# Two-layer hybrid backbone with Fourier, windowed attention, convolution and differential-attention branches

A Trainium2 kernel in raw Bass, and a series of changes to it. Each change is traced through the code, then its result is given.

A Python plan lists the steps of two layers, and each engine but SyncE, which walks the plan's list of raw tiles, walks that list and emits its own share of the steps. SyncE streams weight tiles into a ring of four raw buffers; ScalarE and VectorE split each tile, except those of the `mod` steps, into `w_hi` and `w_lo`, and TensorE projects with three products into four rotating PSUM banks of `work_ps`. A bank passes from TensorE to its reader through `bank_full` and back through `bank_free`. Root-mean-square factors go from VectorE's `ms` through a GPSIMD `pow` into `rms`, numbered by a running root index. Order between engines comes from explicit semaphores: `tick` counts a semaphore's increments and records the latest target in `last`, which `settle()` waits for.

## The inputs

The reference program's inputs, by name, type and shape:

~~~text
x: float32 [1, 256, 1024]
c: float32 [1, 1024]
ctx: float32 [1, 256, 1024]
c_ctx: float32 [1024]
norm_g: float32 [2, 1024]
w_mod: float32 [2, 1024, 3072]
b_mod: float32 [2, 3072]
w_in: float32 [2, 1024, 9728]
q_norm_b: float32 [2, 64]
k_norm_b: float32 [2, 64]
sink_b: float32 [2, 8]
conv_w: float32 [2, 3, 384]
q_norm_d: float32 [2, 64]
k_norm_d: float32 [2, 64]
lam_q1: float32 [2, 64]
lam_k1: float32 [2, 64]
lam_q2: float32 [2, 64]
lam_k2: float32 [2, 64]
subln_d: float32 [2, 128]
w_o_a: float32 [2, 384, 1024]
w_o_b: float32 [2, 512, 1024]
w_o_c: float32 [2, 384, 1024]
w_o_d: float32 [2, 512, 1024]
w_out: float32 [2, 1024, 1024]
~~~

## The kernel

This version passes the check below. Parts that the changes do not touch are left out, as marked.

~~~python
import math
from contextlib import ExitStack
import numpy as np
import concourse.bass as bass
from concourse import mybir
F32 = mybir.dt.float32
F32R = mybir.dt.float32r
ALU = mybir.AluOpType
ACT = mybir.ActivationFunctionType
AX = mybir.AxisListType
P = 128
D = 1024
KD = D // P
SEQ = 256
CTX = 256
TOK = SEQ + CTX
DEPTH = 2
GRID_W = 64
HD = 64
FW, SW, KV, CW, DW = 384, 512, 128, 384, 512
WINDOW = 128
EPS = 1e-6
SCALE = HD ** -0.5
MASKED = -1e30
BIG = 2.0 ** 64
_NAMES = ("a_x", "b_q", "b_k", "b_v", "c_x", "c_b", "c_c", "d_q", "d_k", "d_v",
          "z_a", "z_b", "z_c", "z_d", "m_g")
_WIDTHS = (FW, SW, KV, KV, CW, CW, CW, DW, DW, DW, FW, SW, CW, DW, 4 * D)
COL = dict(zip(_NAMES, np.cumsum((0,) + _WIDTHS[:-1]).tolist()))
RAW = 4
HL = 4
BANKS = 4
V_NORM, V_BMOD, V_CONV, V_SUBLN, V_C, V_CC, V_ROWS = 0, 16, 64, 82, 84, 92, 100
KINDS = ("b_q", "b_k", "d_q", "d_k")
def lam_init(layer):
    return 0.8 - 0.6 * math.exp(-0.3 * layer)
class Step:
    def __init__(self, kind, layer, kw):
        self.kind, self.layer = kind, layer
        self.tiles = []
        self.mods = []
        self.uses = []
        self.__dict__.update(kw)
class Plan:
    def __init__(self):
        self.steps, self.raw, self.split_raw, self.last_use = [], [], [], []
        self.uses = self.groups = self.qk = self.roots = self.z = self.gates = self.mod_tiles = 0
    def add(self, kind, layer, sources=(), mods=(), uses=1, **kw):
        s = Step(kind, layer, kw)
        s.uses = list(range(self.uses, self.uses + uses))
        self.uses += uses
        s.first_tile = len(self.split_raw)
        for i, src in enumerate(mods):
            s.mods.append(len(self.raw))
            last = i == len(mods) - 1
            self.raw.append((src, None, ("use", s.uses[0]) if last else ("tile", self.mod_tiles + 1)))
            self.mod_tiles += not last
        for i, src in enumerate(sources):
            s.tiles.append(len(self.split_raw))
            self.split_raw.append(len(self.raw))
            self.raw.append((src, s.tiles[-1], None))
            self.last_use.append(s.uses[i] if kind == "conv" else s.uses[-1])
        self.steps.append(s)
        return s
    def look_ahead(self):
        barrier = len(self.raw) + RAW
        for s in reversed(self.steps):
            s.ahead = min(s.first_tile + HL, sum(n < barrier for n in self.split_raw))
            if s.mods:
                barrier = s.mods[0] + RAW
    def attention(self, branch, layer):
        after = self.uses
        groups = []
# ... lines 74 to 90 left out
def make_plan():
    p = Plan()
    turn_use = {}
    def w_in(layer, col):
        return ("w_in", layer, col, KD)
    def merge_phase(layer, branch, index, periods):
        n_g = p.z
        merges = []
        for j in range(KD):
# ... lines 100 to 114 left out
            merges.append(m.uses[0])
    def tokens(layer, name, w, src, toks, waiting):
        s = p.add("tokens", layer, src, uses=len(toks), name=name, w=w, toks=toks, qk=p.qk,
                  root=p.roots)
        if name != "d_v":
            p.qk += len(toks)
            p.roots += len(toks)
        for t in waiting:
            p.add("turn_qk", layer, **t)
        if name == "d_v":
            return []
        return [dict(name=name, w=w, t=t, q=s.qk + i) for i, t in enumerate(toks)]
# ... lines 127 to 131 left out
    for layer in range(DEPTH):
# ... lines 133 to 136 left out
        for name in ("d_q", "d_k", "d_v"):
            toks = list(range(4 if both or name != "d_q" else 2))
            for w in range(2):
                c0 = COL[name] + 2 * P * w
                waiting = tokens(layer, name, w, [w_in(layer, c0), w_in(layer, c0 + P)], toks, waiting)
        for i in range(3):
            p.add("conv", layer, [w_in(layer, COL[x] + i * P) for x in ("c_x", "c_c", "c_b", "z_c")],
# ... lines 144 to 149 left out
        for w in range(3):
# ... lines 151 to 153 left out
            else:
                src = [w_in(layer, COL["b_k"]), w_in(layer, COL["b_v"])]
            waiting = tokens(layer, "b_q" if w < 2 else "b_k", w, src, toks, waiting)
        for i in range(4):
            p.add("silu", layer, [w_in(layer, COL["z_d"] + i * P)], i=i, z=p.z)
# ... lines 159 to 195 left out
def hybrid_backbone(nc, a, c, out):
    plan = make_plan()
    steps = plan.steps
    with ExitStack() as ctx:
        def sb(name, shape, dt=F32):
            return ctx.enter_context(nc.sbuf_tensor(name, shape, dt))
        def sem(name):
            return ctx.enter_context(nc.semaphore(name))
# ... lines 204 to 256 left out
        score_ps = ctx.enter_context(nc.psum_tensor("score_ps", [P, 4, TOK], F32))
        work_ps = ctx.enter_context(nc.psum_tensor("work_ps", [P, BANKS, TOK], F32))
# ... lines 259 to 278 left out
        rms_ready = sem("rms_ready")
        diag_ready = sem("diag_ready")
        mod_ready = sem("mod_ready")
        scaled = sem("scaled")
        modulated = sem("modulated")
        h_hi_ready = sem("h_hi_ready")
        h_lo_ready = sem("h_lo_ready")
        sq_ready = sem("sq_ready")
        qn_ready = sem("qn_ready")
        scores_done = sem("scores_done")
        negmax_ready = sem("negmax_ready")
        exp_done = sem("exp_done")
        prob_ready = sem("prob_ready")
        o_clamped = sem("o_clamped")
        o_normed = sem("o_normed")
        tanh_ready = sem("tanh_ready")
        gated = sem("gated")
        g_hi_ready = sem("g_hi_ready")
        g_lo_ready = sem("g_lo_ready")
        mixed_ready = sem("mixed_ready")
# ... lines 299 to 301 left out
        def full(eng, use):
            eng.wait_ge(bank_full[use % BANKS], use // BANKS + 1)
        def moved(eng, use):
            eng.wait_ge(bank_free[use % BANKS], use // BANKS + 1)
        def all_moved(eng, upto):
            for use in range(max(0, upto - BANKS), upto):
                moved(eng, use)
        def bank(use):
            return work_ps[:, use % BANKS]
        def streams(layer):
            return 2 if layer == 0 else 1
        def wide(s):
            return slice(SEQ * s, SEQ * (s + 1))
        def source(src):
            name, layer, col, kt = src
            w = a["w_in" if name == "heads" else name][layer].rearrange("(k p) n -> p k n", p=P)
            if name == "heads":
                return [(w[:, :, col:col + HD], 0, HD), (w[:, :, col + 4 * HD:col + 5 * HD], HD, HD)]
            return [(w[:, :, col:col + P], 0, P)]
# ... lines 321 to 324 left out
        def raw_wait(eng, n):
            eng.wait_ge(raw_landed[n % RAW], landed_at[n])
# ... lines 327 to 330 left out
        def _(sp):
            for t in range(4):
                src = a["x"][0] if t < 2 else a["ctx"][0]
                sp.dma_start(x_in[:, t], src[(t % 2) * P:(t % 2 + 1) * P, :]).then_inc(x_landed, 16)
            for n, (src, m, _) in enumerate(plan.raw):
                if n >= RAW:
                    _, m_old, read = plan.raw[n - RAW]
                    if m_old is not None:
                        sp.wait_ge(lo_ready, m_old + 1)
                    elif read[0] == "use":
                        full(sp, read[1])
                    else:
                        sp.wait_ge(mod_read, read[1])
                if n in dft_before:
                    full(sp, dft_before[n])
                    sp.dma_start(dft_seq, c["dft_seq"]).then_inc(dft_landed, 16)
                for ap, c0, w in source(src):
                    sp.dma_start(w_raw[:, n % RAW, 0:src[3], c0:c0 + w], ap).then_inc(raw_landed[n % RAW], 16)
            for i in range(4):
                sp.wait_ge(row_out, i + 1)
                t, half = i // 2, i % 2
                sp.dma_start(out[0, t * P:(t + 1) * P, half * 512:(half + 1) * 512], prob[:, i]).then_inc(stored, 16)
            sp.wait_ge(stored, 64)
        @block.gpsimd
        def _(pool):
            nc.gpsimd.memset(minus_half[:], -0.5).then_inc(half_set, 1)
            pool.wait_ge(half_set, 1)
            for s in steps:
                if s.kind not in ("norm", "tokens", "d_norm") or (s.kind == "tokens" and s.name == "d_v"):
                    continue
                for i in range(1 if s.kind == "norm" else len(s.uses)):
                    r = s.root + i
                    n = 2 if s.kind == "tokens" and s.name == "b_k" else 4
                    pool.wait_ge(ms_ready, r + 1)
                    nc.gpsimd.tensor_tensor(rms[:, r % 2, 0:n], ms[:, r % 2, 0:n], minus_half[:, 0:n],
                                            ALU.pow).then_inc(rms_ready, 1)
        @block.tensor
        def _(pe):
            def claim(use):
                if use >= BANKS:
                    moved(pe, use - BANKS)
            def done(ins, use):
                ins.then_inc(bank_full[use % BANKS], 1)
            def project(use, out_ap, tiles, hi, lo, cols, kt, weights_move=False, h_wait=None):
                claim(use)
                for k in range(kt):
                    if h_wait is not None:
                        pe.wait_ge(h_lo_ready, h_wait + k + 1)
                    for i, (wp, hp) in enumerate(((w_hi, hi), (w_hi, lo), (w_lo, hi))):
# ... lines 380 to 389 left out
            for s in steps:
                L, u = s.layer, s.uses
                W = SEQ * streams(L)
                if s.tiles and s.kind != "conv":
                    pe.wait_ge(lo_ready, s.tiles[-1] + 1)
                if s.kind == "rows":
                    pe.wait_ge(rows_landed, 16 * 19)
# ... lines 397 to 411 left out
                elif s.kind == "mod":
                    pe.wait_ge(sil_ready, 1)
                    claim(u[0])
                    for i, n in enumerate(s.mods):
# ... lines 416 to 422 left out
                elif s.kind == "norm":
                    pe.wait_ge(squares, KD * (L + 1))
                    claim(u[0])
                    for t in range(4):
# ... lines 427 to 430 left out
                    claim(u[1])
                    pe.wait_ge(diag_ready, L + 1)
                    for t in range(4):
                        last = nc.tensor.matmul(bank(u[1])[:, t * P:(t + 1) * P], ones[:], diag[:, t],
                                                start=True, stop=True)
                    done(last, u[1])
                elif s.kind in ("tokens", "fourier_in"):
                    n = P * len(s.tiles)
                    for t, use in enumerate(u):
                        wait = 2 * KD * L if first_h[L] else None
                        first_h[L] = False
                        project(use, bank(use)[:, 0:n], s.tiles, h_hi, h_lo, slice(t * P, (t + 1) * P),
# ... lines 443 to 455 left out
                elif s.kind == "merge":
                    pe.wait_ge(g_lo_ready, s.n_g)
                    project(u[0], bank(u[0])[:, 0:W], s.tiles, g_hi, g_lo, slice(0, W), s.kt)
                elif s.kind == "out":
                    project(u[0], bank(u[0])[:, 0:W], s.tiles, h_hi, h_lo, slice(0, W), KD,
                            h_wait=2 * KD * L + KD if s.j == 0 else None)
                elif s.kind == "score":
                    if s.g:
# ... lines 464 to 505 left out
                elif s.kind == "d_norm":
                    for t, use in enumerate(u):
                        claim(use)
                        pe.wait_ge(o_normed, (4 if L else 0) + t + 1)
                        for i in range(4):
                            last = nc.tensor.transpose(bank(use)[:, i * P:(i + 1) * P],
# ... lines 512 to 530 left out
                elif s.kind == "turn_out":
                    all_moved(pe, s.after)
                    claim(u[0])
                    for i in range(4):
                        last = nc.tensor.transpose(bank(u[0])[:, i * P:(i + 1) * P],
                                                   xT[:, 4 * s.half + i, s.t * P:(s.t + 1) * P], ident[:])
                    done(last, u[0])
        @block.scalar
        def _(act):
            counts, last = {}, []
            def tick(ins, signal):
                counts[id(signal)] = counts.get(id(signal), 0) + 1
                ins.then_inc(signal, 1)
                last[:] = [signal, counts[id(signal)]]
            def free(ins, use):
                ins.then_inc(bank_free[use % BANKS], 1)
                last[:] = [bank_free[use % BANKS], use // BANKS + 1]
            def settle():
                if last:
                    act.wait_ge(*last)
            split = [0]
            def split_hi(upto):
                while split[0] < min(upto, len(plan.split_raw)):
                    m = split[0]
                    n = plan.split_raw[m]
                    kt = plan.raw[n][0][3]
                    raw_wait(act, n)
                    if m >= HL:
                        full(act, plan.last_use[m - HL])
                    tick(nc.scalar.activation(w_hi[:, m % HL, 0:kt], w_raw[:, n % RAW, 0:kt], ACT.Copy), hi_ready)
                    split[0] += 1
# ... lines 562 to 571 left out
            for i, name in enumerate(("q_norm_b", "k_norm_b", "q_norm_d", "k_norm_d")):
                for L in range(DEPTH):
                    c0 = (L * 4 + i) * HD
                    loads.append((row[:, c0:c0 + HD], a[name][L:L + 1, :]))
            for i, name in enumerate(("lam_q1", "lam_k1", "lam_q2", "lam_k2")):
                loads.append((lam_rows[:, i], a[name].rearrange("(o l) e -> o l e", o=1)))
            for ap, src in loads:
                act.dma_start(ap, src).then_inc(rows_landed, 16)
            def z_gate(s, use):
                W = SEQ * streams(s.layer)
                all_moved(act, s.uses[0])
                full(act, use)
                tick(nc.scalar.activation(th[:, 0:W], bank(use)[:, 0:W], ACT.Tanh, scale=0.5), tanh_ready)
                act.wait_ge(gated, s.z + 1)
                tick(nc.scalar.activation(g_hi[:, s.i, 0:W], tC[:, 0:W], ACT.Copy), g_hi_ready)
            for s in steps:
                L, u = s.layer, s.uses
                settle()
                W = SEQ * streams(L)
                split_hi(s.ahead)
                if s.kind == "rows":
                    act.wait_ge(lam_sums, 1)
                    tick(nc.scalar.activation(lam_tmp[:, 4:8], lam_tmp[:, 0:4], ACT.Exp), lam_exp)
                    act.wait_ge(vec_ready, 1)
                    tick(nc.scalar.activation(c_th[:], vec[:, V_C:V_C + 16], ACT.Tanh, scale=0.5), c_tanh)
                elif s.kind == "turn_x":
                    full(act, u[0])
                    free(nc.scalar.activation(xT[:, s.k], bank(u[0]), ACT.Copy), u[0])
                elif s.kind == "norm":
                    for k in range(KD):
                        if L == 0:
                            all_moved(act, s.after)
                        else:
                            moved(act, s.x_uses[k])
                        tick(nc.scalar.activation(sq_x[:, k], xT[:, k], ACT.Square), squares)
                    act.wait_ge(mod_ready, L + 1)
                    for k in range(KD):
                        act.wait_ge(scaled, KD * L + k + 1)
                        for st in range(2):
                            tick(nc.scalar.activation(mixed[:, k, wide(st)], mixed[:, k, wide(st)], ACT.Identity,
                                                 scale=amp[:, k, st:st + 1],
                                                 bias=modv[:, k, st:st + 1]), modulated)
                        act.wait_ge(modulated, 2 * (KD * L + k + 1))
                        tick(nc.scalar.activation(h_hi[:, k], mixed[:, k], ACT.Copy), h_hi_ready)
                elif s.kind == "tokens":
                    for i, (use, t) in enumerate(zip(u, s.toks)):
                        full(act, use)
                        if s.name == "d_v":
                            free(nc.scalar.activation(v_tok[:, t, s.w * 256:(s.w + 1) * 256],
                                                      bank(use)[:, 0:256], ACT.Copy), use)
                            continue
                        if s.name == "b_k":
                            nc.scalar.activation(v_tok[:, t, 0:P], bank(use)[:, P:2 * P], ACT.Copy)
                        n = P if s.name == "b_k" else 256
                        act.wait_ge(ms_ready, s.root + i)
                        tick(nc.scalar.activation(sq[:, 0:n], bank(use)[:, 0:n], ACT.Square), sq_ready)
                elif s.kind == "turn_qk":
                    full(act, u[0])
                    tok = slice(s.t * P, (s.t + 1) * P)
                    if s.name == "b_k":
                        free(nc.scalar.activation(kT[:, 0, tok], bank(u[0])[:, 0:P], ACT.Copy), u[0])
                    else:
                        to = (kT if s.name == "d_k" else qT)[:, 2 * s.w:2 * s.w + 2, tok]
                        free(nc.scalar.activation(to, bank(u[0])[:, 0:256].rearrange("p (a t) -> p a t", a=2),
                                                  ACT.Copy), u[0])
                elif s.kind == "conv":
                    full(act, u[0])
                    if s.before is not None:
                        moved(act, s.before)
                    free(nc.scalar.activation(conv_x[:, 0:W], bank(u[0])[:, 0:W], ACT.Copy), u[0])
# ... lines 642 to 670 left out
                elif s.kind == "weigh":
                    full(act, u[0])
                    if s.branch == "b":
                        free(nc.scalar.activation(y[:, s.part, wide(s.stream)], bank(u[0])[:, 0:256], ACT.Copy), u[0])
                    else:
                        free(nc.scalar.activation(
                            o_d[:, 2 * s.stream:2 * s.stream + 2, s.part * P:(s.part + 1) * P],
                            bank(u[0])[:, 0:256].rearrange("p (t e) -> p t e", t=2), ACT.Copy), u[0])
                elif s.kind == "d_norm":
                    all_moved(act, u[0])
                    for t in range(len(u)):
                        act.wait_ge(ms_ready, s.root + t)
                        act.wait_ge(o_clamped, (4 if L else 0) + t + 1)
                        tick(nc.scalar.activation(sq, (tB, tC)[t % 2][:], ACT.Square, scale=1.0 / BIG ** 0.5), sq_ready)
                    for t, use in enumerate(u):
                        full(act, use)
                        free(nc.scalar.activation(y[:, :, t * P:(t + 1) * P],
                                                  bank(use).rearrange("p (i q) -> p i q", i=4),
                                                  ACT.Copy, scale=sub_g[:, L:L + 1]), use)
                elif s.kind == "fourier_in":
                    for t, use in enumerate(u):
                        full(act, use)
                        free(nc.scalar.activation(u_a[:, t, s.i * P:(s.i + 1) * P], bank(use)[:, 0:P], ACT.Copy), use)
                elif s.kind == "fourier_seq":
                    full(act, u[0])
                    free(nc.scalar.activation(f_seq[:, 3 * s.stream + s.i], bank(u[0]), ACT.Copy), u[0])
                elif s.kind == "fourier_dim":
                    full(act, u[0])
# ... lines 699 to 708 left out
        def _(dve):
            counts, last = {}, []
            def tick(ins, signal):
                counts[id(signal)] = counts.get(id(signal), 0) + 1
                ins.then_inc(signal, 1)
                last[:] = [signal, counts[id(signal)]]
            def free(ins, use):
                ins.then_inc(bank_free[use % BANKS], 1)
                last[:] = [bank_free[use % BANKS], use // BANKS + 1]
            def settle():
                if last:
                    dve.wait_ge(*last)
            def link(ins):
                tick(ins, dve_own)
                settle()
            split = [0]
            def split_lo(upto):
                while split[0] < min(upto, len(plan.split_raw)):
                    m = split[0]
                    n = plan.split_raw[m]
                    kt = plan.raw[n][0][3]
                    dve.wait_ge(hi_ready, m + 1)
                    tick(nc.vector.tensor_tensor(w_lo[:, m % HL, 0:kt], w_raw[:, n % RAW, 0:kt],
                                            w_hi[:, m % HL, 0:kt].bitcast(F32), ALU.subtract), lo_ready)
                    split[0] += 1
            def h_lo_part(k, count, W):
                dve.wait_ge(h_hi_ready, count)
                tick(nc.vector.tensor_tensor(h_lo[:, k, 0:W], mixed[:, k, 0:W], h_hi[:, k, 0:W].bitcast(F32),
                                        ALU.subtract), h_lo_ready)
            def z_gate(s, use, y_ap):
                W = SEQ * streams(s.layer)
                dve.wait_ge(tanh_ready, s.z + 1)
                ins = nc.vector.scalar_tensor_tensor(tB[:, 0:W], th[:, 0:W], 1.0, bank(use)[:, 0:W], ALU.add, ALU.mult)
                free(ins, use)
                moved(dve, use)
                tick(nc.vector.tensor_tensor(tC[:, 0:W], tB[:, 0:W], y_ap, ALU.mult), gated)
                dve.wait_ge(g_hi_ready, s.z + 1)
                tick(nc.vector.tensor_tensor(g_lo[:, s.i, 0:W], tC[:, 0:W], g_hi[:, s.i, 0:W].bitcast(F32),
                                        ALU.subtract), g_lo_ready)
# ... lines 748 to 771 left out
            for s in steps:
                L, u = s.layer, s.uses
                settle()
                S = streams(L)
                W = SEQ * S
# ... lines 777 to 779 left out
                if s.kind == "rows":
# ... lines 781 to 786 left out
                    tick(nc.vector.tensor_reduce(lam_tmp[:, 0:4], tA[0:1, 0:256].rearrange("p (g e) -> p g e", g=4),
                                            AX.X, ALU.add), lam_sums)
                    dve.wait_ge(lam_exp, 1)
                    link(nc.vector.tensor_tensor(lam_tmp[:, 0:2], lam_tmp[:, 6:8], lam_tmp[:, 4:6], ALU.subtract))
                    for layer in range(DEPTH):
                        ins = nc.vector.tensor_scalar(row[:, 528 + layer:529 + layer], lam_tmp[:, layer:layer + 1],
                                                      -lam_init(layer), None, ALU.add)
                    tick(ins, lam_ready)
                    full(dve, u[0])
                    free(nc.vector.tensor_copy(vec[:], bank(u[0])[:, 0:V_ROWS]), u[0])
                    full(dve, u[1])
                    free(nc.vector.tensor_copy(gains[:].rearrange("p l k e -> p (l k e)"), bank(u[1])), u[1])
                    full(dve, u[2])
                    free(nc.vector.tensor_copy(tail[:], bank(u[2])[:, 0:18]), u[2])
                    moved(dve, u[0])
                    for layer in range(DEPTH):
                        tick(nc.vector.tensor_scalar(sub_g[:, layer:layer + 1], vec[:, V_SUBLN + layer:V_SUBLN + layer + 1],
                                                1.0 - lam_init(layer), None, ALU.mult), vec_ready)
                    dve.wait_ge(c_tanh, 1)
                    tick(nc.vector.scalar_tensor_tensor(sil[:].rearrange("p k s -> p s k"),
                                                   c_th[:].rearrange("p (s k) -> p s k", s=2), 1.0,
                                                   vec[:, V_C:V_C + 16].rearrange("p (s k) -> p s k", s=2),
                                                   ALU.add, ALU.mult), sil_ready)
                elif s.kind == "mod":
                    full(dve, u[0])
                    bias = vec[:, V_BMOD + 24 * L + s.j0:V_BMOD + 24 * L + s.j0 + s.n]
                    ins = nc.vector.scalar_tensor_tensor(
                        modv[:, s.j0:s.j0 + s.n, :], bank(u[0])[:, 0:2 * s.n].rearrange("p (j s) -> p j s", s=2), 0.5,
                        bias.unsqueeze(2).to_broadcast([P, s.n, 2]), ALU.mult, ALU.add)
                    free(ins, u[0])
                    moved(dve, u[0])
                    if s.j0 == 0:
                        g = vec[:, V_NORM + KD * L:V_NORM + KD * (L + 1)]
                        tick(nc.vector.scalar_tensor_tensor(amp[:], modv[:, KD:2 * KD, :], 1.0,
                                                       g.unsqueeze(2).to_broadcast([P, KD, 2]),
                                                       ALU.add, ALU.mult), mod_ready)
                    else:
                        link(nc.vector.tensor_scalar(gatev[:], modv[:, 2 * KD:3 * KD, :], 0.25, None, ALU.mult))
                elif s.kind == "norm":
                    if L == 0:
                        dve.wait_ge(const_landed, 16 * 4)
                        moved(dve, 1)
                    for kd in range(4):
                        gain = gains[:, L, kd]
                        nc.vector.tensor_tensor(rope_g[:, kd, 0], rope[:, 0],
                                                gain.unsqueeze(1).to_broadcast([P, 2, HD]), ALU.mult)
                        to = rope_g[:, kd, 1].rearrange("p t (g s e) -> p t g s e", g=2, s=2)
                        sn = rope[:, 1].rearrange("p t (g s e) -> p t g s e", g=2, s=2)
                        gv = gain.rearrange("p (g s e) -> p g s e", g=2, s=2)
                        for h in range(2):
                            ins = nc.vector.tensor_tensor(to[:, :, :, h], sn[:, :, :, h],
                                                          gv[:, :, 1 - h].unsqueeze(1).to_broadcast([P, 2, 2, 16]),
                                                          ALU.mult)
                    link(ins)
                    full(dve, u[0])
                    r = s.root
                    ins = nc.vector.tensor_scalar(ms[:, r % 2], bank(u[0])[:, 0:4], 1.0 / D, EPS, ALU.mult, ALU.add)
                    tick(ins, ms_ready)
                    dve.wait_ge(rms_ready, r + 1)
                    free(nc.vector.tensor_copy(tB[:, 0:4], bank(u[0])[:, 0:4]), u[0])
                    for t in range(4):
                        ins = nc.vector.tensor_scalar(diag[:, t], ident[:], rms[:, r % 2, t:t + 1], None, ALU.mult)
                    tick(ins, diag_ready)
                    full(dve, u[1])
                    for k in range(KD):
                        ins = nc.vector.tensor_tensor(mixed[:, k], xT[:, k], bank(u[1]), ALU.mult)
                        tick(ins, scaled)
                        if k:
                            h_lo_part(k - 1, 2 * KD * L + k, TOK)
                    h_lo_part(KD - 1, 2 * KD * L + KD, TOK)
                    free(nc.vector.tensor_copy(tB[:, 0:4], bank(u[1])[:, 0:4]), u[1])
                elif s.kind == "tokens" and s.name != "d_v":
                    nh = 2 if s.name == "b_k" else 4
                    n = nh * HD
                    kd = KINDS.index(s.name)
                    for i, (use, t) in enumerate(zip(u, s.toks)):
                        q, r = s.qk + i, s.root + i
                        dve.wait_ge(sq_ready, r - L)
                        link(nc.vector.tensor_reduce(tA[:, 0:nh], sq[:, 0:n].rearrange("p (h e) -> p h e", e=HD),
                                                     AX.X, ALU.add))
                        tick(nc.vector.tensor_scalar(ms[:, r % 2, 0:nh], tA[:, 0:nh], 1.0 / HD, EPS,
                                                ALU.mult, ALU.add), ms_ready)
                        ps = bank(use)[:, 0:n].rearrange("p (h e) -> p h e", e=HD)
                        tb = tB[:, 0:n].rearrange("p (h e) -> p h e", e=HD)
                        if t < 2:
                            nc.vector.tensor_tensor(tb, ps, rope_g[:, kd, 0, t].unsqueeze(1).to_broadcast([P, nh, HD]),
                                                    ALU.mult)
                            p5 = bank(use)[:, 0:n].rearrange("p (h g s e) -> p h g s e", g=2, s=2, e=16)
                            t5 = tC[:, 0:n].rearrange("p (h g s e) -> p h g s e", g=2, s=2, e=16)
                            sn = rope_g[:, kd, 1, t].rearrange("p (g s e) -> p g s e", g=2, s=2)
                            for h in range(2):
                                ins = nc.vector.tensor_tensor(t5[:, :, :, h], p5[:, :, :, 1 - h],
                                                              sn[:, :, h].unsqueeze(1).to_broadcast([P, nh, 2, 16]),
                                                              ALU.mult)
                            free(ins, use)
# ... lines 882 to 941 left out
                elif s.kind == "score":
# ... lines 943 to 959 left out
                    else:
                        tick(nc.vector.tensor_scalar(negmax, top, -SCALE, None, ALU.mult), negmax_ready)
                    waiting.append(s)
                elif s.kind == "turn":
                    for i, use in enumerate(u):
                        if i % 2:
                            full(dve, use)
                            e, t = (i // 2, i % 2) if s.branch == "b" else (0, i)
                            free(nc.vector.tensor_copy(
                                probT[:, e, 0:s.kb, t * P:(t + 1) * P],
                                bank(use)[:, 0:s.kb * P].rearrange("p (k q) -> p k q", k=s.kb)), use)
                elif s.kind == "d_norm":
                    def clamp(t):
                        tick(nc.vector.tensor_scalar((tB, tC)[t % 2][:], o_d[:, t], BIG, -BIG, ALU.min, ALU.max),
                             o_clamped)
                    all_moved(dve, u[0])
                    clamp(0)
                    for t in range(len(u)):
                        r = s.root + t
                        dve.wait_ge(sq_ready, r - L)
                        if t + 1 < len(u):
                            clamp(t + 1)
                            settle()
                        link(nc.vector.tensor_reduce(tA[:, 0:4], sq.rearrange("p (h e) -> p h e", e=P),
                                                     AX.X, ALU.add))
                        link(nc.vector.tensor_scalar(tA[:, 4:8], tA[:, 0:4], BIG, BIG / P, ALU.min, ALU.mult))
                        tick(nc.vector.tensor_scalar(ms[:, r % 2], tA[:, 4:8], EPS, None, ALU.add), ms_ready)
                        dve.wait_ge(rms_ready, r + 1)
                        link(nc.vector.scalar_tensor_tensor(tA[:, 8:12], tA[:, 0:4], BIG, rms[:, r % 2],
                                                            ALU.is_lt, ALU.mult))
                        o = o_d[:, t].rearrange("p (h e) -> p h e", e=P)
                        tick(nc.vector.tensor_tensor(o, o, tA[:, 8:12].unsqueeze(2).to_broadcast([P, 4, P]),
                                                     ALU.mult), o_normed)
def constants():
    n = np.arange(SEQ)
    seq = 2 * np.pi * ((n[:, None] * n[None, :]) % SEQ) / SEQ
    cs = np.concatenate([np.cos(seq), np.sin(seq)], axis=1).astype(np.float32)
    d = np.arange(HD)
    dim = 2 * np.pi * ((d[:, None] * d[None, :]) % HD) / HD
    norm = 1.0 / math.sqrt(SEQ * HD)
    dft_dim = np.stack([np.kron(np.eye(2), np.cos(dim) * norm), np.kron(np.eye(2), -np.sin(dim) * norm)], axis=1)
    nf = HD // 4
    freq = np.float32(10000.0) ** (-np.arange(nf, dtype=np.float32) / np.float32(nf))
    ar = (n // GRID_W).astype(np.float32)[:, None] * freq[None, :]
    ac = (n % GRID_W).astype(np.float32)[:, None] * freq[None, :]
    cos = np.concatenate([np.cos(ar), np.cos(ar), np.cos(ac), np.cos(ac)], axis=1)
    sin = np.concatenate([-np.sin(ar), np.sin(ar), -np.sin(ac), np.sin(ac)], axis=1)
    rope = np.stack([cos, sin]).reshape(2, 2, P, HD).transpose(2, 0, 1, 3)
    q = np.arange(P)[:, None]
    k = np.arange(P)[None, :]
    masks = np.stack([np.where(k + P - q <= WINDOW, 0.0, MASKED), np.where(q + P - k <= WINDOW, 0.0, MASKED)], axis=1)
    return {
        "ident": np.eye(P, dtype=np.float32),
        "dft_seq": np.ascontiguousarray(cs.reshape(2, P, 2 * SEQ).transpose(1, 0, 2)),
        "dft_dim": np.ascontiguousarray(dft_dim.astype(np.float32)),
        "rope": np.ascontiguousarray(rope.astype(np.float32)),
        "masks": np.ascontiguousarray(masks.astype(np.float32)),
    }
_INS = ["x", "c", "ctx", "c_ctx", "norm_g", "w_mod", "b_mod", "w_in", "q_norm_b", "k_norm_b", "sink_b",
        "conv_w", "q_norm_d", "k_norm_d", "lam_q1", "lam_k1", "lam_q2", "lam_k2", "subln_d",
        "w_o_a", "w_o_b", "w_o_c", "w_o_d", "w_out"]
def kernel(**inputs):
# ... lines 1022 to 1025 left out
    for name in _INS:
        v = np.ascontiguousarray(inputs[name])
        arrays[f"in_{name}"] = v
        ins[name] = nc.dram_tensor(f"in_{name}", v.shape, mybir.dt.from_np(v.dtype), kind="ExternalInput").ap()
    for name, v in constants().items():
        arrays[f"const_{name}"] = v
        consts[name] = nc.dram_tensor(f"const_{name}", v.shape, mybir.dt.from_np(v.dtype), kind="ExternalInput").ap()
    out = nc.dram_tensor("out_0", (1, SEQ, D), F32, kind="ExternalOutput").ap()
# ... lines 1034 to 1037 left out
~~~

## The check

Each version is built for the chip and then run in the instruction-level simulator with its race detector on. The run must end, and the outputs must be finite and agree with the reference within bounds. A version can fail by a data race (a PSUM bank conflict among them), a semaphore race, a deadlock, NaN or inf, wrong values, a read of memory that it has not written, or a refusal by the build. The simulator fills memory that was never written with NaN and refuses most reads of bytes that still belong to an earlier tile.

## Change 1, to the kernel above

~~~diff
--- before.py
+++ after.py
@@ -977,19 +977,14 @@
                     for t in range(len(u)):
                         r = s.root + t
                         dve.wait_ge(sq_ready, r - L)
-                        if t + 1 < len(u):
-                            clamp(t + 1)
-                            settle()
-                        link(nc.vector.tensor_reduce(tA[:, 0:4], sq.rearrange("p (h e) -> p h e", e=P),
+                        link(nc.vector.tensor_reduce(tA[:, 0:4], sq[:].rearrange("p (h e) -> p h e", e=P),
                                                      AX.X, ALU.add))
-                        link(nc.vector.tensor_scalar(tA[:, 4:8], tA[:, 0:4], BIG, BIG / P, ALU.min, ALU.mult))
-                        tick(nc.vector.tensor_scalar(ms[:, r % 2], tA[:, 4:8], EPS, None, ALU.add), ms_ready)
+                        tick(nc.vector.tensor_scalar(ms[:, r % 2], tA[:, 0:4], 1.0 / P, EPS,
+                                                ALU.mult, ALU.add), ms_ready)
                         dve.wait_ge(rms_ready, r + 1)
-                        link(nc.vector.scalar_tensor_tensor(tA[:, 8:12], tA[:, 0:4], BIG, rms[:, r % 2],
-                                                            ALU.is_lt, ALU.mult))
                         o = o_d[:, t].rearrange("p (h e) -> p h e", e=P)
-                        tick(nc.vector.tensor_tensor(o, o, tA[:, 8:12].unsqueeze(2).to_broadcast([P, 4, P]),
-                                                     ALU.mult), o_normed)
+                        tick(nc.vector.tensor_tensor(o, o, rms[:, r % 2].unsqueeze(2).to_broadcast([P, 4, P]),
+                                                ALU.mult), o_normed)
 def constants():
     n = np.arange(SEQ)
     seq = 2 * np.pi * ((n[:, None] * n[None, :]) % SEQ) / SEQ
~~~

In VectorE's `d_norm` branch, the clamps after `clamp(0)` and the `BIG` arithmetic go, so `ms` comes from `tA` with factor `1.0 / P` and `rms` multiplies `o_d` directly. Two things are to be checked: whether `ms` holds the mean square of `o_d` at the scale ScalarE's `Square` gives `sq`, and whether `o_clamped` reaches every count that ScalarE waits for.

ScalarE fills `sq` with `ACT.Square` and `scale=1.0 / BIG ** 0.5`. `BIG` is 2^64, so the scale is 2^-32; the Trainium skill's ScalarE page applies it before the function, which leaves `sq` at 2^-64 times the squares. The old code multiplied back by `BIG / P`. The new `ms` multiplies `tA` by `1.0 / P` only, so the mean square is 2^64 too small. That is a wrong value, but outputs are compared only if the run ends.

`clamp(0)` raises `o_clamped` by one, and no other call of `clamp` is left in the branch. In layer 0 ScalarE waits `act.wait_ge(o_clamped, (4 if L else 0) + t + 1)`, so for 1, then for 2. The first `Square` runs, and VectorE ticks `ms_ready` and brings `o_normed` to 1. At t = 1 ScalarE's `ms_ready` wait is met, and it parks on `o_clamped` at 1 against 2.

VectorE parks at `dve.wait_ge(sq_ready, r - L)`, which needs that second `Square`. TensorE waits for `o_normed` at 2, which VectorE raises after its wait. The three stand still and the run cannot end.

Verdict: it deadlocks.

Result: the version deadlocked.

~~~text
DeadlockException: Deadlock detected!
simulate(): machine quiescent with 35 timeline(s) still parked — deadlock:
  core 0 I-11743: parked on SemWait { wait: SyncWait { sync_type: semaphore, id: 136, ant_name: Some("sq_ready"), wait_mode: sem_ge_imm, wait_value: Some(18), wait_reg: None }, receive_overhead_ns: 7 }
  core 0 I-11745: parked on DeviceAcquire { device: Engine { engine: DVE, component: WAIT_STAGE }, role: OTHER, parts: DeviceParts { mask: 65535, mode: 0 } }
  core 0 I-11747: parked on DeviceAcquire { device: Engine { engine: DVE, component: WAIT_STAGE }, role: OTHER, parts: DeviceParts { mask: 65535, mode: 0 } }
  core 0 I-11749: parked on DeviceAcquire { device: Engine { engine: DVE, component: WAIT_STAGE }, role: OTHER, parts: DeviceParts { mask: 65535, mode: 0 } }
[cut]
~~~

## Change 2, to the kernel above

~~~diff
--- before.py
+++ after.py
@@ -817,9 +817,9 @@
                     moved(dve, u[0])
                     if s.j0 == 0:
                         g = vec[:, V_NORM + KD * L:V_NORM + KD * (L + 1)]
-                        tick(nc.vector.scalar_tensor_tensor(amp[:], modv[:, KD:2 * KD, :], 1.0,
+                        nc.vector.scalar_tensor_tensor(amp[:], modv[:, KD:2 * KD, :], 1.0,
                                                        g.unsqueeze(2).to_broadcast([P, KD, 2]),
-                                                       ALU.add, ALU.mult), mod_ready)
+                                                       ALU.add, ALU.mult).then_inc(mod_ready, 1)
                     else:
                         link(nc.vector.tensor_scalar(gatev[:], modv[:, 2 * KD:3 * KD, :], 0.25, None, ALU.mult))
                 elif s.kind == "norm":
@@ -841,16 +841,16 @@
                     full(dve, u[0])
                     r = s.root
                     ins = nc.vector.tensor_scalar(ms[:, r % 2], bank(u[0])[:, 0:4], 1.0 / D, EPS, ALU.mult, ALU.add)
-                    tick(ins, ms_ready)
+                    ins.then_inc(ms_ready, 1)
                     dve.wait_ge(rms_ready, r + 1)
                     free(nc.vector.tensor_copy(tB[:, 0:4], bank(u[0])[:, 0:4]), u[0])
                     for t in range(4):
                         ins = nc.vector.tensor_scalar(diag[:, t], ident[:], rms[:, r % 2, t:t + 1], None, ALU.mult)
-                    tick(ins, diag_ready)
+                    ins.then_inc(diag_ready, 1)
                     full(dve, u[1])
                     for k in range(KD):
                         ins = nc.vector.tensor_tensor(mixed[:, k], xT[:, k], bank(u[1]), ALU.mult)
-                        tick(ins, scaled)
+                        ins.then_inc(scaled, 1)
                         if k:
                             h_lo_part(k - 1, 2 * KD * L + k, TOK)
                     h_lo_part(KD - 1, 2 * KD * L + KD, TOK)
@@ -864,8 +864,8 @@
                         dve.wait_ge(sq_ready, r - L)
                         link(nc.vector.tensor_reduce(tA[:, 0:nh], sq[:, 0:n].rearrange("p (h e) -> p h e", e=HD),
                                                      AX.X, ALU.add))
-                        tick(nc.vector.tensor_scalar(ms[:, r % 2, 0:nh], tA[:, 0:nh], 1.0 / HD, EPS,
-                                                ALU.mult, ALU.add), ms_ready)
+                        nc.vector.tensor_scalar(ms[:, r % 2, 0:nh], tA[:, 0:nh], 1.0 / HD, EPS,
+                                                ALU.mult, ALU.add).then_inc(ms_ready, 1)
                         ps = bank(use)[:, 0:n].rearrange("p (h e) -> p h e", e=HD)
                         tb = tB[:, 0:n].rearrange("p (h e) -> p h e", e=HD)
                         if t < 2:
~~~

Five VectorE `tick` calls in the `mod`, `norm` and `tokens` branches become plain `then_inc` on the same semaphores, so they no longer update `counts` or `last`. Two things are to be checked: whether every later VectorE access to `tA`, `ms` or `amp` is still ordered after the instructions no longer recorded, and whether no wait depends on the `ms_ready` count that `d_norm` still takes from `tick`.

`ms_ready` rises by one per root under either call, so after root r it stands at r + 1. In `tokens` the `ms` write of root r reads `tA`. The next root's `tensor_reduce` overwrites `tA` after its `sq_ready` wait, met by that root's `Square`, which sits behind `act.wait_ge(ms_ready, s.root + i)`, there r + 1. So root r's read has ended, and the same chain parts the `ms` writes of r and r + 2.

In `norm`, `dve.wait_ge(rms_ready, r + 1)` follows the `ms` write. `full(dve, u[1])` needs TensorE, which waited for `diag_ready`. `h_lo_part` waits for `h_hi_ready`, raised by ScalarE behind both `scaled` and `mod_ready`; the latter covers `amp`.

`counts` now sees `ms_ready` only from `d_norm`, so its target starts at 1, below the semaphore. There the next recording call is a `link`, whose `tick` puts `dve_own` into `last` before `settle()` runs, so that target is never waited for. GPSIMD and ScalarE wait for root indices, not for `counts`, and every increment remains.

Verdict: it passes the check.

Result: the version passed the check.

## Change 3, on top of change 2

~~~diff
--- before.py
+++ after.py
@@ -800,13 +800,13 @@
                     free(nc.vector.tensor_copy(tail[:], bank(u[2])[:, 0:18]), u[2])
                     moved(dve, u[0])
                     for layer in range(DEPTH):
-                        tick(nc.vector.tensor_scalar(sub_g[:, layer:layer + 1], vec[:, V_SUBLN + layer:V_SUBLN + layer + 1],
-                                                1.0 - lam_init(layer), None, ALU.mult), vec_ready)
+                        nc.vector.tensor_scalar(sub_g[:, layer:layer + 1], vec[:, V_SUBLN + layer:V_SUBLN + layer + 1],
+                                                1.0 - lam_init(layer), None, ALU.mult).then_inc(vec_ready, 1)
                     dve.wait_ge(c_tanh, 1)
-                    tick(nc.vector.scalar_tensor_tensor(sil[:].rearrange("p k s -> p s k"),
+                    nc.vector.scalar_tensor_tensor(sil[:].rearrange("p k s -> p s k"),
                                                    c_th[:].rearrange("p (s k) -> p s k", s=2), 1.0,
                                                    vec[:, V_C:V_C + 16].rearrange("p (s k) -> p s k", s=2),
-                                                   ALU.add, ALU.mult), sil_ready)
+                                                   ALU.add, ALU.mult).then_inc(sil_ready, 1)
                 elif s.kind == "mod":
                     full(dve, u[0])
                     bias = vec[:, V_BMOD + 24 * L + s.j0:V_BMOD + 24 * L + s.j0 + s.n]
@@ -864,8 +864,8 @@
                         dve.wait_ge(sq_ready, r - L)
                         link(nc.vector.tensor_reduce(tA[:, 0:nh], sq[:, 0:n].rearrange("p (h e) -> p h e", e=HD),
                                                      AX.X, ALU.add))
-                        nc.vector.tensor_scalar(ms[:, r % 2, 0:nh], tA[:, 0:nh], 1.0 / HD, EPS,
-                                                ALU.mult, ALU.add).then_inc(ms_ready, 1)
+                        tick(nc.vector.tensor_scalar(ms[:, r % 2, 0:nh], tA[:, 0:nh], 1.0 / HD, EPS,
+                                                ALU.mult, ALU.add), ms_ready)
                         ps = bank(use)[:, 0:n].rearrange("p (h e) -> p h e", e=HD)
                         tb = tB[:, 0:n].rearrange("p (h e) -> p h e", e=HD)
                         if t < 2:
~~~

In VectorE's `rows` branch the `sub_g` and `sil` writes use plain `then_inc`, while the `tokens` write of `ms` returns to `tick` on `ms_ready`. Two things are to be checked: whether any wait taken from `tick`'s `ms_ready` count is right although `norm` increments `ms_ready` outside `counts`, and whether ScalarE's `d_norm` reads of `sub_g` are ordered after the writes of both layers.

In the version it starts from, `norm` raises `ms_ready` by a plain `then_inc`; here `tokens` and `d_norm` tick it. Layer L has had L + 1 norms, so the recorded target is 1 low in layer 0 and 2 low in layer 1. A wait for it cannot park. It loses no order either: in `tokens` it replaces the target of a `link` that had just settled. The next root's `Square` passes `act.wait_ge(ms_ready, s.root + i)` only after the `ms` write, and in `tokens` VectorE waits for that `Square` before the next `tensor_reduce` overwrites `tA`; before any other overwrite it has passed `dve.wait_ge(rms_ready, r + 1)`, which GPSIMD meets only behind the `ms` write. In `d_norm` a `link` replaces the target before settling.

Both `sub_g` columns are written in `rows`, and `act.wait_ge(vec_ready, 1)` covers only the first. The second is followed on VectorE's queue by the `sil` write, `mod`, `norm` and the clamps. ScalarE's `d_norm` waits for `o_clamped` before it reads `sub_g`. TensorE's `mod` waits for `sil_ready` and VectorE's `mod` waits for that bank, so the `sil` write has completed before any clamp. The Trainium skill's pages make VectorE's queue strict FIFO, and its VectorE page reports that one intervening op removes a stale read. Before the change `sil_ready` replaced `vec_ready` in `last`, and `settle()` waited for it; that wait is gone, but the chain through `mod` gives the same order before any clamp, and no printed line waits for `vec_ready` at 2. Both columns have landed by then.

Verdict: it passes the check.

Result: the version passed the check.
